# A change to a kernel

A Trainium2 kernel in raw Bass. Each change is traced through the code before it is run; then its result is given, and at the end why.

## The inputs

From the reference program:

~~~python
D_MODEL = 1024
BATCH = 1
SEQ = 512
DEPTH = 2
DEC_BATCH = 1
DEC_SEQ = 32
PAST_LEN = 256
CHUNK = 64
N_META = 16
A_HEADS = 8
A_NOPE = 64
A_ROPE = 32
A_V = 64
A_LORA = 256
ROPE_THETA = 10000.0
B_QHEADS = 8
B_KVHEADS = 2
B_G = B_QHEADS // B_KVHEADS
B_HD = 64
B_WINDOW = 128
B_WCHUNKS = B_WINDOW // CHUNK
C_HEADS = 4
C_DK = 128
C_DV = 256
C_LOWRANK = 16
C_TAU = 16.0
C_BLOCK = 16
D_FF = 4 * D_MODEL
N_BRANCH = 3
Q_BLOCK = 128
EPS = 1e-6
NEG = -1e30
SPLITS = (A_HEADS * A_NOPE, A_HEADS * A_ROPE, A_LORA, A_ROPE,
          B_QHEADS * B_HD, B_KVHEADS * B_HD, B_KVHEADS * B_HD,
          C_HEADS * C_DK, C_HEADS * C_DK, C_HEADS * C_DV, C_LOWRANK, C_HEADS * C_DV,
          N_BRANCH * D_MODEL)
D_IN = sum(SPLITS)
kernel_name = 'hybrid_mla_swa_gla_stream_step'
_drawn_inputs = setup_inputs
def setup_inputs(seed: int = 0) -> dict:
    key = jax.random.key(seed)
    ks = iter(jax.random.split(key, 32))
    def nrm(shape, scale=1.0):
        return scale * jax.random.normal(next(ks), shape, jnp.float32)
    def gain(shape):
        return 1.0 + 0.05 * jax.random.normal(next(ks), shape, jnp.float32)
    win = min(B_WINDOW, PAST_LEN)
    return {
        'x_prompt': nrm((BATCH, SEQ, D_MODEL)),
        'x_sample': nrm((DEC_BATCH, DEC_SEQ, D_MODEL)),
        'cache_A_ckv': nrm((DEPTH, DEC_BATCH, PAST_LEN, A_LORA)),
        'cache_A_krope': nrm((DEPTH, DEC_BATCH, PAST_LEN, A_ROPE)),
        'cache_A_meta_ckv': nrm((DEPTH, DEC_BATCH, N_META, A_LORA)),
        'cache_A_meta_krope': nrm((DEPTH, DEC_BATCH, N_META, A_ROPE)),
        'cache_B_k': nrm((DEPTH, DEC_BATCH, win, B_KVHEADS, B_HD)),
        'cache_B_v': nrm((DEPTH, DEC_BATCH, win, B_KVHEADS, B_HD)),
        'cache_B_meta_k': nrm((DEPTH, DEC_BATCH, N_META, B_KVHEADS, B_HD)),
        'cache_B_meta_v': nrm((DEPTH, DEC_BATCH, N_META, B_KVHEADS, B_HD)),
        'state_C': nrm((DEPTH, DEC_BATCH, C_HEADS, C_DK, C_DV), 0.5),
        'meta_tokens': nrm((N_META, D_MODEL)),
        'g_pre_mix': gain((DEPTH, D_MODEL)),
        'w_in': nrm((DEPTH, D_MODEL, D_IN), D_MODEL ** -0.5),
        'g_kv': gain((DEPTH, A_LORA)),
        'w_uk': nrm((DEPTH, A_LORA, A_HEADS, A_NOPE), A_LORA ** -0.5),
        'w_uv': nrm((DEPTH, A_LORA, A_HEADS, A_V), A_LORA ** -0.5),
        'b_sinks': nrm((DEPTH, B_QHEADS), 0.5),
        'w_alpha': nrm((DEPTH, C_LOWRANK, C_HEADS * C_DK), C_LOWRANK ** -0.5),
        'b_alpha': nrm((DEPTH, C_HEADS * C_DK), 0.1),
        'g_gla': gain((DEPTH, C_DV)),
        'w_up_a': nrm((DEPTH, A_HEADS * A_V, D_MODEL), (A_HEADS * A_V) ** -0.5),
        'w_up_b': nrm((DEPTH, B_QHEADS * B_HD, D_MODEL), (B_QHEADS * B_HD) ** -0.5),
        'w_up_c': nrm((DEPTH, C_HEADS * C_DV, D_MODEL), (C_HEADS * C_DV) ** -0.5),
        'w_out': nrm((DEPTH, D_MODEL, D_MODEL), D_MODEL ** -0.5),
        'g_post_mix': gain((DEPTH, D_MODEL)),
        'g_pre_mlp': gain((DEPTH, D_MODEL)),
        'w_ff1': nrm((DEPTH, D_MODEL, D_FF), D_MODEL ** -0.5),
        'w_ff2': nrm((DEPTH, D_FF, D_MODEL), D_FF ** -0.5),
        'g_post_mlp': gain((DEPTH, D_MODEL)),
    }
def setup_inputs(seed=0):
    import zlib
    import numpy as np
    out = dict(_drawn_inputs(seed))
    spreads = {}
    factors = {'b_sinks': 8.0}
    for name, (base, spread) in spreads.items():
        noise = np.random.default_rng([zlib.crc32(name.encode()), seed]).standard_normal(out[name].shape)
        drawn = base * np.exp(spread * noise) if base else spread * noise
        out[name] = jnp.asarray(drawn.astype(out[name].dtype))
    for name, factor in factors.items():
        out[name] = (out[name] * factor).astype(out[name].dtype)
    return out
~~~

## The kernel

This version passes the check below. Parts that the changes do not touch are left out, as marked.

~~~python
import concourse.bass as bass
from concourse import mybir
from contextlib import ExitStack
import numpy as np
F32 = mybir.dt.float32
F32R = mybir.dt.float32r
ALU = mybir.AluOpType
ACT = mybir.ActivationFunctionType
AX = mybir.AxisListType
P = 128
D = 1024
KD = D // P
SEQ, META, DEC = 512, 16, 32
T = SEQ + META + DEC
# ... lines 15 to 29 left out
META0, SAMP0 = SEQ, SEQ + META
MIXED = META + DEC
CKEYS = PAST + META
NBLK = T // BLK
K_META, K_FRAME = CKEYS + META + DEC, CKEYS + 2 * META + DEC
KCOLS = K_FRAME + SEQ
# ... lines 36 to 86 left out
    def done(self, engine, name=None):
        self.count[engine] += 1
        if name is not None:
            key = engine, self.layer, name
            assert key not in self.seen, key
            self.seen[key] = self.count[engine]
        return 1
    def mark(self, engine, name):
        self.seen[engine, self.layer, name] = self.count[engine]
# ... lines 96 to 99 left out
def build(nc, io, known):
    st = Steps(known)
    ctx = ExitStack()
    with ctx:
# ... lines 104 to 115 left out
        row = 4 * T
# ... lines 117 to 149 left out
        def c_(name, rows=P):
            a, w = CONST[name]
            return const[0:rows, a:a + w]
# ... lines 153 to 157 left out
        def wt(name, shape, dt=F32, off=None):
# ... lines 159 to 163 left out
        kra, _ = wt("kra", [P, T])
        keep = wk["next"]
        state, _ = wt("state", [P, 8, C_DV])
        amat, _ = wt("amat", [P, T])
        ktok, _ = wt("ktok", [P, 6, 128])
        ebl = [wt(f"ebl{i}", [P, T])[0] for i in range(2)]
        cproj = [wt(f"cproj{i}", [P, 6, T])[0] for i in range(2)]
        kend, _ = wt("kend", [P, T])
        bcum = [wt(f"bcum{i}", [P, T])[0] for i in range(2)]
        zlog, _ = wt("zlog", [P, T])
        ztmp, _ = wt("ztmp", [P, T])
        lsig, _ = wt("lsig", [P, T])
        level, _ = wt("level", [P, 2 * SEQ + (SEQ + DEC) + 3 * T + HALF])
# ... lines 177 to 187 left out
        q_cat = at("q_cat", [P, A_HEADS, T], F32, keep)
        oa_raw = at("oa_raw", [P, 4, 2, T], F32, keep)[:, :, 0, :]
        oa_lo = at("oa_lo", [P, 4, 2, T], F32R, keep)[:, :, 0, :]
        oa_hi = at("oa_hi", [P, 4, 2, T], F32R, keep)[:, :, 1, :]
        wk["next"] = keep + 8 * row
        k_cat, k_off = wt("k_cat", [P, A_HEADS, KCOLS])
        qr = at("qr", [P, 2, T], F32, k_off + 6 * 4 * KCOLS)
        qcos = at("qcos", [P, T], F32, k_off + 4 * 4 * KCOLS)
        ckv, _ = wt("ckv", [P, KL, T])
        cct = at("cct", [P, KL, CKEYS], F32, r_x + 4 * row)
        va, _ = wt("va", [P, 4, 512])
        va_48, _ = wt("va_48", [P, 512])
        va_mix, va_cm = va_48[0:MIXED, :], va_48[64:64 + META, :]
        va_c, _ = wt("va_c", [P, 2, 512])
        p_off = wk["next"]
        prob = [wt(f"prob{i}", [P, 1056])[0] for i in range(2)]
# ... lines 204 to 206 left out
        ptf, _ = wt("ptf", [P, 2, 512])
        ptm, _ = wt("ptm", [META, 256])
        stat, _ = wt("stat", [P, 2, 24])
# ... lines 210 to 217 left out
        kb, _ = wt("kb", [P, T])
        vb, _ = wt("vb", [P, T])
        v_own, _ = wt("v_own", [P, 4, 128])
        v_prev, _ = wt("v_prev", [80, 3, 128])
        v_mix, _ = wt("v_mix", [MIXED, 128])
        kb_c, _ = wt("kb_c", [P, WIN + META])
        vb_c, _ = wt("vb_c", [P, 128])
        vb_cm, _ = wt("vb_cm", [META, 128])
        assert wk["next"] <= p_off, (wk["next"], p_off)
        dps = [ctx.enter_context(nc.psum_tensor(f"dense{i}", [P, 512], F32)) for i in range(2)]
        ps = ctx.enter_context(nc.psum_tensor("att", [P, 6, 512], F32))
        S0, S1, M_, T0, T1, O_ = range(6)
        PAIRS = [slice(0, 2), slice(3, 5)]
        pe_done, act_done, dve_done, pool_done = (sem(n) for n in ("pe_done", "act_done", "dve_done", "pool_done"))
# ... lines 232 to 276 left out
        TAIL, TAIL_SELF = {}, 2 * 128 + 4 * (META + DEC) // 2 + DEC // 2
# ... lines 278 to 288 left out
        def program(block):
            H = (slice(0, HALF), slice(HALF, T))
            def A(e, n, layer=None):
                return st.at(e, n, st.layer if layer is None else layer)
# ... lines 293 to 320 left out
                return "dve" if k in (2, 5) else "pool"
            def evac_engine(kind):
                return "act" if kind in ("ck", "cg", "out", "ff1", "vb") else "dve"
# ... lines 324 to 330 stand in the diff
                    for i, u in enumerate(units):
                        plan.append((at_l, ("half", u, 1 - hf)))
                        if i == 0:
                            plan.extend([(l, ("ms", post, hf)), (l, ("norm", post, hf))])
                        if i == LAP - 2:
                            plan.extend([(l, ("ms", pre, hf)), (l, ("tokens", pre, hf))])
            def layer_plan(l):
                order = []
                dn = iter(range(LAP, NU))
                def dense(k=1):
                    for _ in range(k):
                        order.append(("dense", next(dn)))
# ... lines 343 to 396 left out
                order.append(("prep_a", 0))
                for steps in ((1, 2), (3, 4, 5), (10, 11), (6, 7), (8, 9, 12, 13)):
                    dense()
                    if steps[0] == 1:
                        gla_steps((last, "v oc"))
# ... lines 402 to 409 stand in the diff
                order.append(("prep_b", 1))
                dense(2)
                for j in range(len(JOBS["b"]) + 2):
                    order.append(("att", "b", j))
                    dense()
# ... lines 415 to 468 left out
            for l_ in range(DEPTH):
                for u in range(NU):
                    n_ = sum(slot_of[k] == slot_of[l_, u] for k in loads)
# ... lines 472 to 531 left out
                return None
            def sig_free(b, n):
                if b == "c":
                    return (dve_done, A("dve", f"evac {UIDX['up_c', n - 2]} 0 1")) if n >= 2 else (dve_done, A("dve", f"gla out {C_HEADS - 1} 1"))
# ... lines 536 to 550 stand in the diff
                xs = io["x"].rearrange("(k p) t -> p k t", p=P)
                def load_x(hf):
                    for g in range(2):
                        sp.dma_start(x[:, 4 * g:4 * g + 4, H[hf]], xs[:, 4 * g:4 * g + 4, H[hf]]).then_inc(x_loaded[2 * hf + g], 16)
# ... lines 555 to 570 left out
                for l, u in list(slot_of)[LAP:]:
                    if slot_before[l, u] is not None:
                        pl, pu = slot_before[l, u]
                        sp.wait_ge(pe_done, A("pe", f"dense {pu}", pl))
                    if (l, u) in guard_of:
                        gl, gu = guard_of[l, u]
                        sp.wait_ge(pe_done, A("pe", f"dense {gu}", gl))
# ... lines 578 to 589 left out
            def _(pe):
# ... lines 591 to 597 left out
                def dense_unit(u, hfs):
                    kind, n = UNITS[u]
                    nout, kt = outs_of(kind)
# ... lines 601 to 653 left out
                def gla(h, s):
# ... lines 655 to 666 left out
                    if s == "p lev 0":
# ... lines 668 to 674 left out
                        for i, pair in enumerate(PAIR):
                            pe.wait_ge(dve_done, A("dve", f"gla lev {h} {i}"))
                            for n_, m in enumerate(pair):
                                e = level_of(m)
                                rows = 64 if m == 64 else P
                                for sb in range(4):
                                    c0 = 256 * n_ + 64 * sb
                                    late = halves_of(m, e[:, 128 * sb:128 * sb + 128])[1]
                                    mm = pe.matmul(ps[0:rows, PAIR_BANK[i], c0:c0 + 64].rearrange("p (g t) -> p g t", t=m),
                                                   e[:, 128 * sb:128 * sb + rows], late, start=(n_ == 0 and sb == 0), stop=True,
                                                   skip_group_check=True)
                            mm.then_inc(pe_done, st.done("pe", f"gla lev {h} {i}"))
                    if s == "p lev 1":
# ... lines 688 to 707 left out
                        for a, n in ((META0, META), (SAMP0, DEC)):
                            c0 = TAIL_SELF + a - META0
                            mm = pe.matmul(ps[0:n, O_, c0:c0 + n], kk[:, a:a + n], q[:, a:a + n], start=False, stop=True,
                                           skip_group_check=True)
# ... lines 712 to 744 left out
                    if s == "p o":
                        pe.wait_ge(dve_done, A("dve", f"gla state {h}"))
                        for vt in range(2):
                            for sb in range(6):
                                a, n = SUPER[sb]
                                if n == 128:
                                    dst = ps[:, (M_, O_)[vt], a:a + n]
                                else:
                                    dst = ps[:, T1, 48 * vt + a - SEQ:48 * vt + a - SEQ + n]
# ... lines 754 to 816 left out
                def scores(br, j):
                    _, t, i = JOBS[br][j]
                    if br == "a":
                        if j >= 1:
                            pe.wait_ge(dve_done, A("dve", f"a shift {j - 1}"))
                        if j == 0:
                            pe.wait_ge(k_spread, 16 * A_HEADS * (l + 1))
                            for e, name in PREP_A_OVER:
                                pe.wait_ge({"act": act_done, "dve": dve_done, "pool": pool_done}[e], A(e, name))
                        for a in range(2):
# ... lines 827 to 840 stand in the diff
                        else:
                            pe.wait_ge(act_done, A("act", "b vtok"))
                            pe.wait_ge(dve_done, A("dve", "b vtok"))
# ... lines 844 to 846 left out
                        for g in range(B_G):
                            if i < 4:
                                c0 = 208 * (g % 2)
                                qc = slice(128 * i, 128 * i + 128)
                                parts = [(0, 192, kb[r64, 128 * i - 64:128 * i + 128])] if i > 0 else [(64, 128, kb[r64, qc])]
                                parts.append((192, META, kb[r64, META0:SAMP0]))
                                rows = P
                            else:
                                c0 = 192 * (g % 2)
                                qc = slice(META0, T)
                                parts = [(0, WIN + META, kb_c[r64, :]), (WIN + META, MIXED, kb[r64, META0:T])]
                                rows = MIXED
# ... lines 859 to 862 left out
                def turn(br, j):
                    _, t, i = JOBS[br][j]
                    pe.wait_ge(pool_done, A("pool", f"{br} prob {j}"))
                    if j >= 1:
# ... lines 867 to 885 stand in the diff
                                o = 0 if i > 0 else -64
                                c = slice(128 * g, 128 * g + 128)
                                if i > 0:
                                    pe.transpose(ps[0:64, T1, c], pb[:, g, 0:64], c_("ident"))
                                pe.transpose(ps[:, T0, c], pb[:, g, 64 + o:192 + o], c_("ident"))
                                mm = pe.matmul(ps[64:80, T1, c], pb[:, g, 192 + o:208 + o], c_("ident"), start=True, stop=True,
                                               skip_group_check=True)
                            else:
                                idn = const[0:MIXED, 0:MIXED]
# ... lines 895 to 897 left out
                                mm = pe.transpose(ps[0:META, M_, c], pb[0:MIXED, g, 128:144], idn)
                    mm.then_inc(pe_done, st.done("pe", f"{br} turn {j}"))
                def values(br, j):
                    _, t, i = JOBS[br][j]
                    pe.wait_ge(dve_done, A("dve", f"{br} turned {j}"))
# ... lines 903 to 921 stand in the diff
                            dst = ps[64 * t:64 * t + 64, O_, 0:512]
                            pe.matmul(dst, v_own[:, i, hc], ptf[:, 0, :], start=True, stop=False)
                            r = slice(0 if i > 0 else 64, 80)
                            mm = pe.matmul(dst, v_prev[r, max(i - 1, 0), hc], ptf[r, 1, :], start=False, stop=True)
                        else:
                            dst = ps[64 * t:64 * t + 64, O_, 0:192]
# ... lines 928 to 931 left out
                def prep_b(s):
                    if s == 0:
# ... lines 934 to 939 left out
                        for i in range(3):
                            pe.matmul(ps[64:80, T1, 128 * i:128 * i + 128], vb[:, META0:SAMP0], c_("ident"), start=True, stop=True,
                                      skip_group_check=True)
# ... lines 943 to 968 left out
            def _(act):
# ... lines 970 to 979 left out
                def round_tile(dst, src, wait, name):
                    act.wait_ge(*wait)
                    act.activation(dst, src, ACT.Copy).then_inc(act_done, st.done("act", name))
                def link(ins, name=None):
                    ins.then_inc(act_done, st.done("act", name))
                    act.wait_ge(act_done, st.count["act"])
# ... lines 986 to 1042 left out
                def square(u, hf, src):
# ... lines 1044 to 1047 left out
                    dst = nsum[:, 0, H[hf]] if n == 0 else nsum[:, 2, H[i % 2]]
# ... lines 1049 to 1057 left out
                def square_x(which, hf, ready):
                    for k in range(KD):
# ... lines 1060 to 1062 left out
                        dst = nsum[:, 1, H[hf]] if k == 0 else nsum[:, 3, H[k % 2]]
# ... lines 1064 to 1173 left out
                def prep_a(s):
# ... lines 1175 to 1205 left out
                    if s == 0:
# ... lines 1207 to 1210 left out
                        act.activation(rstd[:, :], rstd[:, :], ACT.Exp, scale=-0.5).then_inc(act_done, st.done("act", "c rstd"))
                    if s not in ("square", "load", 0) and prep_evac(s) == "act":
# ... lines 1213 to 1230 left out
                        else:
                            for i, (_, _, n, dst) in enumerate(VA_TILES[s - 10]):
                                act.activation(dst, ps[0:n, pair.start + i, :], ACT.Copy).then_inc(
                                    act_done, st.done("act", f"prep a {s}" if i == len(VA_TILES[s - 10]) - 1 else None))
                def att(br, j):
# ... lines 1236 to 1255 stand in the diff
                for l, step in order:
                    st.layer = l
                    if step[0] in ("dense", "half"):
                        hfs = (0, 1) if step[0] == "dense" else (step[2],)
# ... lines 1260 to 1307 left out
            def _(dve):
                def link(ins, name=None):
                    ins.then_inc(dve_done, st.done("dve", name))
                    dve.wait_ge(dve_done, st.count["dve"])
# ... lines 1312 to 1322 left out
                def evac(u, outs, hfs):
# ... lines 1324 to 1333 left out
                    for o in (range(outs_of(kind)[0]) if outs is None else outs):
                        for hf in hfs:
# ... lines 1336 to 1338 left out
                            if kind.startswith("gate"):
                                dve.wait_ge(act_done, A("act", f"gate ln {u} {hf}"))
                                s = sig[:, n % 2, c]
                                ins = dve.scalar_tensor_tensor(s, src, 0.0, s, ALU.min, ALU.subtract)
# ... lines 1343 to 1368 left out
                            elif kind == "up_c":
# ... lines 1370 to 1372 left out
                                ins = dve.tensor_tensor(y[:, n, c], sig[:, n % 2, c], src, ALU.mult)
                            elif kind in ("up_a", "up_b"):
                                dve.wait_ge(act_done, A("act", f"sig {UIDX['gate_' + kind[-1], n + o]} {hf}"))
                                ins = dve.tensor_tensor(sig[:, o, c], sig[:, o, c], src, ALU.mult)
                            elif kind == "ff2":
# ... lines 1378 to 1382 left out
                                else:
                                    if hf == 0:
                                        dve.wait_ge(dve_done, A("dve", f"evac {UIDX['ff2', n - 8]} 0 1"))
                                    ins = dve.tensor_tensor(facc[:, m, c], facc[:, m, c], src, ALU.add)
# ... lines 1387 to 1446 left out
                def gla(h, s):
# ... lines 1448 to 1457 left out
                    if s.startswith("v lev"):
# ... lines 1459 to 1463 left out
                        for m in PAIR[i]:
                            for (e0, e1), (t0, t1) in spans_of(m):
# ... lines 1466 to 1469 left out
                                ins = dve.tensor_tensor(e_late, e_late, q_late, ALU.mult)
# ... lines 1471 to 1485 left out
                    if s.startswith("v amat"):
# ... lines 1487 to 1513 left out
                        else:
# ... lines 1515 to 1519 left out
                            for a, n in ((META0, META), (SAMP0, DEC)):
                                c0 = TAIL_SELF + a - META0
# ... lines 1522 to 1529 left out
                    if s == "v state":
# ... lines 1531 to 1535 left out
                        for sb in range(6):
                            a, n = SUPER[sb]
                            bank = (S0, S1, T0)[sb // 2]
                            kv = ps[:, bank, 256 * (sb % 2):256 * (sb % 2) + 256]
# ... lines 1540 to 1564 left out
                def prep_a(s):
# ... lines 1566 to 1591 left out
                    if s >= 4 and prep_evac(s) == "dve":
                        pair = prep_pair(s)
                        dve.wait_ge(pe_done, A("pe", f"prep a {s}"))
                        if s < 8:
                            if s == 7:
                                dve.wait_ge(act_done, A("act", "qraw 1"))
                            for a, r in ((0, slice(0, 64)), (1, slice(64, 128))):
# ... lines 1599 to 1601 left out
                                dve.tensor_copy(k_cat[0:64, h, CKEYS:K_META], ps[r, pair.start + 1, 256:256 + MIXED]).then_inc(dve_done, st.done("dve"))
# ... lines 1603 to 1609 left out
                        else:
                            for i, (_, _, n, dst) in enumerate(VA_TILES[s - 10]):
                                dve.tensor_copy(dst, ps[0:n, pair.start + i, :]).then_inc(dve_done, st.done("dve", f"prep a {s}" if i == len(VA_TILES[s - 10]) - 1 else None))
                def att(br, j, up):
# ... lines 1614 to 1620 stand in the diff
                        sm = stat[0:rows, j % 2, :]
                        dve.wait_ge(pe_done, A("pe", f"{br} scores {j}"))
                        if j >= 2:
                            dve.wait_ge(pe_done, A("pe", f"{br} turn {j - 2}"))
                            dve.wait_ge(pool_done, A("pool", f"{br} prob {j - 2}"))
                        elif br == "b":
                            dve.wait_ge(pe_done, A("pe", f"a turn {len(jobs) - 1}"))
                        if br == "a" and i < 4:
                            nf = 128 * (i + 1)
                            c0 = nf if i == 3 else META + nf
                            link(dve.memset(ps[0:CHUNK, S0:S1 + 1, c0 - CHUNK:c0], NEG))
                        if br == "a" and i < 3:
# ... lines 1633 to 1639 stand in the diff
                            dve.tensor_reduce(sm[:, 0:2], ps[:, S0:S1 + 1, 0:nf], AX.X, ALU.max).then_inc(dve_done, st.done("dve"))
                            link(dve.tensor_reduce(sm[:, 2:4], mt, AX.X, ALU.max))
                            link(dve.tensor_tensor(sm[:, 4:6], sm[:, 0:2], sm[:, 2:4], ALU.max))
# ... lines 1643 to 1657 stand in the diff
                                    dist = c_("dist")[:, 208 - nk:208]
                                else:
                                    src = ps[0:rows, S0 + g // 2, 192 * (g % 2):192 * (g % 2) + 192]
                                    dist = c_("dist_s", rows)
                                slope = 2.0 ** -(4 * t + g + 1)
                                dve.scalar_tensor_tensor(pb[0:rows, g, 0:nk], dist, -slope / B_SCALE, src, ALU.mult, ALU.add
                                                         ).then_inc(dve_done, st.done("dve", f"b bias {j}" if g == 3 else None))
                            link(dve.tensor_scalar(pb[0:rows, :, nk], p_("sinks", 4 * t, 4, rows), 1.0 / B_SCALE, None, ALU.mult))
# ... lines 1666 to 1672 stand in the diff
                        jj = j - 1
                        _, t, i = JOBS[br][jj]
                        if jj >= 1:
# ... lines 1676 to 1689 stand in the diff
                            dve.tensor_copy(ptf[r, 1, :], ps[r, T1, :]).then_inc(dve_done, st.done("dve", f"b turned {jj}"))
                        else:
                            dve.tensor_copy(ptf[:, 0, 0:192], ps[:, T0, 0:192]).then_inc(dve_done, st.done("dve"))
                            dve.tensor_copy(ptf[0:MIXED, 1, 0:192], ps[0:MIXED, T1, 0:192]).then_inc(dve_done, st.done("dve"))
                            dve.tensor_copy(ptm[:, 0:192], ps[0:META, M_, 0:192]).then_inc(dve_done, st.done("dve", f"b turned {jj}"))
                    if j >= 2:
                        jj = j - 2
                        _, t, i = JOBS[br][jj]
                        dve.wait_ge(pe_done, A("pe", f"{br} values {jj}"))
# ... lines 1699 to 1704 stand in the diff
                            dve.tensor_copy(ob_raw[r, :, qc], ps[r, O_, 0:4 * w].rearrange("p (g n) -> p g n", g=4)
# ... lines 1706 to 1714 stand in the diff
                        early = order[at_step - 1][1][0] == "att" and UNITS[step[1]][0] in ("up_a", "up_b")
                        evac(step[1], [1] if early else None, (0, 1))
                    elif step[0] == "half":
                        evac(step[1], None, (step[2],))
# ... lines 1719 to 1729 left out
                    elif step[0] == "prep_b":
                        if step[1] == 1:
                            dve.wait_ge(pe_done, A("pe", "b vtok"))
                            dve.tensor_copy(v_prev[:, :, :].rearrange("p a n -> p (a n)"), ps[0:80, T1, 0:384]).then_inc(dve_done, st.done("dve"))
                            dve.tensor_copy(v_mix[:, :], ps[0:MIXED, M_, 0:128]).then_inc(dve_done, st.done("dve", "b vtok"))
# ... lines 1735 to 1745 left out
            def _(pool):
                def link(ins, name=None):
                    ins.then_inc(pool_done, st.done("pool", name))
                    pool.wait_ge(pool_done, st.count["pool"])
# ... lines 1750 to 1787 left out
                def gla(h, s):
                    bc = bcum[h % 2]
                    if s == "v arg 0" and h == 0:
                        pool.wait_ge(dve_done, A("dve", "gla scan 0"))
                        pool.memset(k_rope[:, :], 0.0).then_inc(pool_done, st.done("pool", "rope zero"))
                        pool.memset(amat[:, :], 0.0).then_inc(pool_done, st.done("pool"))
                        link(pool.memset(state[:, 0, :], 0.0), "gla zero")
                    if s.startswith("v arg"):
# ... lines 1796 to 1799 left out
                        for m in PAIR[i]:
                            for (e0, e1), (t0, t1) in spans_of(m):
# ... lines 1802 to 1804 left out
                                pool.tensor_tensor(e_first, ref, b_first, ALU.subtract).then_inc(pool_done, st.done("pool"))
                                ins = pool.tensor_tensor(e_late, b_late, ref, ALU.subtract)
                                done = m == PAIR[i][1] and t1 in (SEQ if m == 32 else T,)
                                ins.then_inc(pool_done, st.done("pool", f"gla arg {h} {i}" if done else None))
                    if s == "v end":
                        if h > 0:
                            pool.wait_ge(pe_done, A("pe", f"gla ktok {h - 1} 1"))
                        for a, w, b in ((0, 128, 4), (META0, META, 1), (SAMP0, DEC, 1)):
                            src = bc[:, a:a + w * b].rearrange("p (b t) -> p b t", b=b)
                            pool.tensor_tensor(kend[:, a:a + w * b].rearrange("p (b t) -> p b t", b=b),
                                               src[:, :, w - 1:w].to_broadcast([P, b, w]), src, ALU.subtract
                                               ).then_inc(pool_done, st.done("pool", f"gla kend {h}" if a == SAMP0 else None))
                def att(br, j):
# ... lines 1818 to 1832 stand in the diff
                        lo_tile(ob_lo[:, :, BLOCKS[i]], ob_raw[:, :, BLOCKS[i]], ob_hi[:, :, BLOCKS[i]], f"ob lo {i}", f"ob hi {i}")
                for l, step in order:
                    st.layer = l
                    if step[0] in ("dense", "half"):
                        evac(step[1], (0, 1) if step[0] == "dense" else (step[2],))
# ... lines 1838 to 1861 left out
    def put(name, value, rows=P):
# ... lines 1863 to 1925 left out
        elif kind in ("up_a", "up_b"):
# ... lines 1927 to 1956 left out
    two = range(DEPTH)
# ... lines 1958 to 1983 left out
    _, known = program(None)
    nc, _ = program(known)
# ... lines 1986 to 1996 left out
~~~

## The check

Each version is built for the chip and then run in the instruction-level simulator with its race detector on. The run must end, and the outputs must be finite and agree with the reference within bounds. A version can fail by a data race, a semaphore race, a deadlock, NaN or inf, wrong values, a read of memory that it has not written, or a refusal by the build. The simulator fills memory that was never written with NaN and refuses most reads of bytes that still belong to an earlier tile.

## Change 1, to the kernel above

~~~diff
--- before.py
+++ after.py
@@ -324,7 +324,7 @@
             plan = []
             U_MIX, V_MLP = [UIDX["out", n] for n in range(KD - LAP, KD)], [UIDX["ff1", n] for n in range(LAP)]
             U_MLP, V_NEXT = [UIDX["ff2", 32 - LAP + n] for n in range(LAP)], list(range(LAP))
-            JOBS = {"a": [("a", t, i) for t in range(4) for i in range(5)], "b": [("b", kv, i) for kv in range(2) for i in range(5)]}
+            JOBS = {"a": [("a", t, i) for t in range(4) for i in range(4)], "b": [("b", kv, i) for kv in range(2) for i in range(5)]}
             jobs = JOBS["a"]
             def lap(l, post, pre, first, second):
                 for hf, (at_l, units) in enumerate((first, second)):
@@ -402,8 +402,7 @@
                     order.extend([("prep_a", s) for s in steps])
                 for j in range(len(JOBS["a"]) + 2):
                     order.append(("att", "a", j))
-                    if j not in (5, 10, 15, 21):
-                        dense()
+                    dense()
                 dense(2)
                 order.append(("prep_b", 0))
                 dense(2)
@@ -536,15 +535,17 @@
                 if b == "a" and n < 2:
                     return dve_done, A("dve", f"evac {UIDX['up_c', n + 6]} 0 1")
                 return pool_done, A("pool", f"y a {n + 6}" if n < 2 else f"y {b} {n - 2}")
+            def tiles_of(br, i):
+                return (0, 4) if br == "a" and i == 0 else (i,)
             def key_count(br, i):
                 if br == "a":
                     return 128 * (i + 1) + META if i < 4 else 320
                 return (144 if i == 0 else 208) if i < 4 else 192
-            def prob_view(br, j):
-                _, t, i = JOBS[br][j]
+            def prob_view(br, j, i):
                 nk = key_count(br, i)
                 if br == "a":
-                    return prob[j % 2][:, 0:2 * nk].rearrange("p (a n) -> p a n", a=2)
+                    c0 = 2 * key_count("a", 0) if i == 4 else 0
+                    return prob[j % 2][:, c0:c0 + 2 * nk].rearrange("p (a n) -> p a n", a=2)
                 return prob[j % 2][:, 0:4 * (nk + 1)].rearrange("p (a n) -> p a n", a=4)
             @block.sync
             def _(sp):
@@ -827,14 +828,14 @@
                             h = 2 * t + a
                             if i < 3:
                                 mm = pe.matmul(ps[:, S0 + a, 0:META + 128 * (i + 1)], q_cat[:, h, 128 * i:128 * i + 128],
-                                               k_cat[:, h, K_META:K_FRAME + 128 * (i + 1)], start=True, stop=True)
-                            elif i == 3:
+                                               k_cat[:, h, K_META:K_FRAME + 128 * (i + 1)], start=True, stop=True, skip_group_check=True)
+                            else:
                                 pe.matmul(ps[:, S0 + a, 0:SEQ], q_cat[:, h, 384:SEQ], k_cat[:, h, K_FRAME:KCOLS], start=True, stop=True)
                                 mm = pe.matmul(ps[:, M_, META * a:META * a + META], q_cat[:, h, 384:SEQ], k_cat[:, h, K_META:K_FRAME],
                                                start=(a == 0), stop=True, skip_group_check=True)
-                            else:
-                                mm = pe.matmul(ps[0:MIXED, S0 + a, 0:K_META], q_cat[:, h, META0:T], k_cat[:, h, 0:K_META],
-                                               start=True, stop=True)
+                            if i == 0:
+                                mm = pe.matmul(ps[0:MIXED, S0 + a, 144:144 + K_META], q_cat[:, h, META0:T], k_cat[:, h, 0:K_META],
+                                               start=False, stop=True, skip_group_check=True)
                     else:
                         if j >= 1:
                             pe.wait_ge(dve_done, A("dve", f"b bias {j - 1}"))
@@ -867,19 +868,19 @@
                         pe.wait_ge(dve_done, A("dve", f"{br} turned {j - 1}"))
                     if j >= 2:
                         pe.wait_ge(dve_done, A("dve", f"{br} o {j - 2}"))
-                    pb = prob_view(br, j)
+                    pb = prob_view(br, j, i)
                     if br == "a":
                         for a in range(2):
-                            if i < 4:
-                                for kt in range(i + 1):
-                                    pe.transpose(ps[:, T0 + a, 128 * kt:128 * kt + 128], pb[:, a, META + 128 * kt:META + 128 * kt + 128],
-                                                 c_("ident"))
-                                mm = pe.transpose(ps[0:META, O_, 256 + 128 * a:384 + 128 * a],
-                                                  pb[:, a, 0:META], c_("ident"))
-                            else:
+                            for kt in range(i + 1):
+                                pe.transpose(ps[:, T0 + a, 128 * kt:128 * kt + 128], pb[:, a, META + 128 * kt:META + 128 * kt + 128],
+                                             c_("ident"))
+                            mm = pe.transpose(ps[0:META, O_, 256 + 128 * a:384 + 128 * a],
+                                              pb[:, a, 0:META], c_("ident"))
+                            if i == 0:
+                                pm = prob_view(br, j, 4)
                                 idn = const[0:MIXED, 0:MIXED]
                                 for n_, (c0, w) in enumerate(((0, 128), (128, 128), (CKEYS, MIXED), (PAST, META))):
-                                    mm = pe.transpose(ps[0:w, T0 + a, 48 * n_:48 * n_ + 48], pb[0:MIXED, a, c0:c0 + w], idn)
+                                    mm = pe.transpose(ps[0:w, T0 + a, 128 + 48 * n_:176 + 48 * n_], pm[0:MIXED, a, c0:c0 + w], idn)
                     else:
                         for g in range(B_G):
                             if i < 4:
@@ -903,19 +904,20 @@
                     if j >= 1:
                         pe.wait_ge(dve_done, A("dve", f"{br} o {j - 1}"))
                     if br == "a":
-                        w = 128 if i < 4 else MIXED
-                        if i < 4:
-                            parts = [(va[:, kt, :], lambda a, kt=kt: ptf[:, a, 128 * kt:128 * kt + 128]) for kt in range(i + 1)]
-                            parts.append((va_mix[0:META, :], lambda a: ptm[:, 128 * a:128 * a + 128]))
-                        else:
-                            parts = [(va_c[:, 0, :], lambda a: ptf[:, a, 0:48]), (va_c[:, 1, :], lambda a: ptf[:, a, 48:96]),
-                                     (va_mix[:, :], lambda a: ptf[0:MIXED, a, 96:144]),
-                                     (va_cm[:, :], lambda a: ptf[64:64 + META, a, 144:192])]
-                        for n_, (v, pt) in enumerate(parts):
-                            for a in range(2):
-                                hc = slice(64 * (2 * t + a), 64 * (2 * t + a) + 64)
-                                mm = pe.matmul(ps[64 * a:64 * a + 64, O_, 0:w], v[:, hc], pt(a),
-                                               start=(n_ == 0), stop=(n_ == len(parts) - 1))
+                        for tile in tiles_of(br, i)[::-1]:
+                            c = slice(0, 128) if tile < 4 else slice(128, 128 + MIXED)
+                            if tile < 4:
+                                parts = [(va[:, kt, :], lambda a, kt=kt: ptf[:, a, 128 * kt:128 * kt + 128]) for kt in range(i + 1)]
+                                parts.append((va_mix[0:META, :], lambda a: ptm[:, 128 * a:128 * a + 128]))
+                            else:
+                                parts = [(va_c[:, 0, :], lambda a: ptf[:, a, 128:176]), (va_c[:, 1, :], lambda a: ptf[:, a, 176:224]),
+                                         (va_mix[:, :], lambda a: ptf[0:MIXED, a, 224:272]),
+                                         (va_cm[:, :], lambda a: ptf[64:64 + META, a, 272:320])]
+                            for n_, (v, pt) in enumerate(parts):
+                                for a in range(2):
+                                    hc = slice(64 * (2 * t + a), 64 * (2 * t + a) + 64)
+                                    mm = pe.matmul(ps[64 * a:64 * a + 64, O_, c], v[:, hc], pt(a),
+                                                   start=(n_ == 0), stop=(n_ == len(parts) - 1), skip_group_check=True)
                     else:
                         hc = slice(64 * t, 64 * t + 64)
                         if i < 4:
@@ -1236,20 +1238,21 @@
                     n = len(JOBS[br])
                     if j < n:
                         _, t, i = JOBS[br][j]
-                        pb = prob_view(br, j)
-                        nk = key_count(br, i)
-                        rows = P if i < 4 else MIXED
-                        act.wait_ge(dve_done, A("dve", f"{br} shift {j}"))
                         k = 2 if br == "a" else 4
-                        w = nk if br == "a" else nk + 1
                         sc = A_SCALE if br == "a" else B_SCALE
-                        for a in range(k):
-                            act.activation(pb[0:rows, a, 0:w], pb[0:rows, a, 0:w], ACT.Exp, scale=sc,
-                                           accum_out=stat[0:rows, j % 2, 8 + a:9 + a]
-                                           ).then_inc(act_done, st.done("act", f"{br} exp {j}" if a == k - 1 else None))
-                    if br == "a" and j >= 6 and (j - 6) % 5 == 0:
-                        t = (j - 6) // 5
-                        round_tile(oa_hi[:, t, :], oa_raw[:, t, :], (dve_done, A("dve", f"a o {5 * t + 4}")), f"oa hi {t}")
+                        for tile in tiles_of(br, i):
+                            act.wait_ge(dve_done, A("dve", f"{br} shift {j} {tile}"))
+                            pb = prob_view(br, j, tile)
+                            w = pb.shape[2]
+                            rows = P if tile < 4 else MIXED
+                            s0 = 10 if br == "a" and tile == 4 else 8
+                            for a in range(k):
+                                act.activation(pb[0:rows, a, 0:w], pb[0:rows, a, 0:w], ACT.Exp, scale=sc,
+                                               accum_out=stat[0:rows, j % 2, s0 + a:s0 + a + 1]
+                                               ).then_inc(act_done, st.done("act", f"{br} exp {j} {tile}" if a == k - 1 else None))
+                    if br == "a" and j >= 5 and (j - 5) % 4 == 0:
+                        t = (j - 5) // 4
+                        round_tile(oa_hi[:, t, :], oa_raw[:, t, :], (dve_done, A("dve", f"a o {4 * t + 3}")), f"oa hi {t}")
                     if br == "b" and j >= 7:
                         i = j - 7
                         round_tile(ob_hi[:, :, BLOCKS[i]], ob_raw[:, :, BLOCKS[i]], (dve_done, A("dve", f"b o {j - 2}")), f"ob hi {i}")
@@ -1614,7 +1617,7 @@
                     n = len(JOBS[br])
                     if j < n:
                         _, t, i = JOBS[br][j]
-                        pb = prob_view(br, j)
+                        pb = prob_view(br, j, i)
                         nk = key_count(br, i)
                         k = 2 if br == "a" else 4
                         rows = P if i < 4 else MIXED
@@ -1633,7 +1636,9 @@
                             link(dve.tensor_reduce(sm[:, 4:6], ps[:, S0:S1 + 1, 0:nk], AX.X, ALU.max))
                             mx = sm[:, 4:6].rearrange("p (a n) -> p a n", n=1)
                             dve.tensor_tensor(pb[:, :, :], ps[:, S0:S1 + 1, 0:nk], mx.to_broadcast([P, 2, nk]), ALU.subtract
-                                              ).then_inc(dve_done, st.done("dve", f"a shift {j}"))
+                                              ).then_inc(dve_done, st.done("dve", f"a shift {j} {i}"))
+                            if i > 0:
+                                st.mark("dve", f"a shift {j}")
                         elif br == "a" and i == 3:
                             nf = nk - META
                             mt = ps[0:rows, M_, 0:32].rearrange("p (a n) -> p a n", a=2)
@@ -1643,15 +1648,19 @@
                             mx = sm[:, 4:6].rearrange("p (a n) -> p a n", n=1)
                             dve.tensor_tensor(pb[:, :, META:nk], ps[:, S0:S1 + 1, 0:nf], mx.to_broadcast([P, 2, nf]), ALU.subtract).then_inc(dve_done, st.done("dve"))
                             dve.tensor_tensor(pb[:, :, 0:META], mt, mx.to_broadcast([P, 2, META]), ALU.subtract
-                                              ).then_inc(dve_done, st.done("dve", f"a shift {j}"))
-                        elif br == "a":
+                                              ).then_inc(dve_done, st.done("dve", f"a shift {j} {i}"))
+                            st.mark("dve", f"a shift {j}")
+                        if br == "a" and i == 0:
+                            pb = prob_view(br, j, 4)
+                            rows = MIXED
+                            sm = stat[0:rows, j % 2, :]
                             ms = c_("mask_s", MIXED).rearrange("p (a n) -> p a n", a=1).to_broadcast([MIXED, 2, 320])
-                            link(dve.tensor_tensor(pb[0:rows, :, :], ps[0:rows, S0:S1 + 1, 0:320], ms, ALU.add))
-                            link(dve.tensor_reduce(sm[:, 4:6], pb[0:rows, :, :], AX.X, ALU.max))
-                            mx = sm[:, 4:6].rearrange("p (a n) -> p a n", n=1)
+                            link(dve.tensor_tensor(pb[0:rows, :, :], ps[0:rows, S0:S1 + 1, 144:464], ms, ALU.add), f"a shift {j}")
+                            link(dve.tensor_reduce(sm[:, 6:8], pb[0:rows, :, :], AX.X, ALU.max))
+                            mx = sm[:, 6:8].rearrange("p (a n) -> p a n", n=1)
                             dve.tensor_tensor(pb[0:rows, :, :], pb[0:rows, :, :], mx.to_broadcast([rows, 2, 320]), ALU.subtract
-                                              ).then_inc(dve_done, st.done("dve", f"a shift {j}"))
-                        else:
+                                              ).then_inc(dve_done, st.done("dve", f"a shift {j} 4"))
+                        elif br == "b":
                             for g in range(4):
                                 if i < 4:
                                     src = ps[:, S0 + g // 2, 208 * (g % 2) + 208 - nk:208 * (g % 2) + 208]
@@ -1666,7 +1675,7 @@
                             link(dve.tensor_reduce(sm[:, 4:8], pb[0:rows, :, :], AX.X, ALU.max))
                             mx = sm[:, 4:8].rearrange("p (a n) -> p a n", n=1)
                             dve.tensor_tensor(pb[0:rows, :, :], pb[0:rows, :, :], mx.to_broadcast([rows, 4, nk + 1]), ALU.subtract
-                                              ).then_inc(dve_done, st.done("dve", f"b shift {j}"))
+                                              ).then_inc(dve_done, st.done("dve", f"b shift {j} {i}"))
                     if up is not None:
                         evac(up, [0], (0, 1))
                     if 1 <= j <= n:
@@ -1676,14 +1685,12 @@
                             dve.wait_ge(pe_done, A("pe", f"{br} values {jj - 1}"))
                         dve.wait_ge(pe_done, A("pe", f"{br} turn {jj}"))
                         if br == "a":
-                            if i < 4:
-                                nf = 128 * (i + 1)
-                                dve.tensor_copy(ptf[:, :, 0:nf], ps[:, T0:T1 + 1, 0:nf]).then_inc(dve_done, st.done("dve"))
-                                dve.tensor_copy(ptm[:, 0:256], ps[0:META, O_, 256:512]).then_inc(dve_done, st.done("dve", f"a turned {jj}"))
-                            else:
-                                dve.tensor_copy(ptf[:, :, 0:96], ps[:, T0:T1 + 1, 0:96]).then_inc(dve_done, st.done("dve"))
-                                dve.tensor_copy(ptf[0:MIXED, :, 96:144], ps[0:MIXED, T0:T1 + 1, 96:144]).then_inc(dve_done, st.done("dve"))
-                                dve.tensor_copy(ptf[64:64 + META, :, 144:192], ps[0:META, T0:T1 + 1, 144:192]).then_inc(dve_done, st.done("dve", f"a turned {jj}"))
+                            nf = 224 if i == 0 else 128 * (i + 1)
+                            dve.tensor_copy(ptf[:, :, 0:nf], ps[:, T0:T1 + 1, 0:nf]).then_inc(dve_done, st.done("dve"))
+                            if i == 0:
+                                dve.tensor_copy(ptf[0:MIXED, :, 224:272], ps[0:MIXED, T0:T1 + 1, 224:272]).then_inc(dve_done, st.done("dve"))
+                                dve.tensor_copy(ptf[64:64 + META, :, 272:320], ps[0:META, T0:T1 + 1, 272:320]).then_inc(dve_done, st.done("dve"))
+                            dve.tensor_copy(ptm[:, 0:256], ps[0:META, O_, 256:512]).then_inc(dve_done, st.done("dve", f"a turned {jj}"))
                         elif i < 4:
                             dve.tensor_copy(ptf[:, 0, :], ps[:, T0, :]).then_inc(dve_done, st.done("dve"))
                             r = slice(0 if i > 0 else 64, 80)
@@ -1699,6 +1706,8 @@
                         qc = slice(128 * i, 128 * i + 128) if i < 4 else slice(META0, T)
                         w = 128 if i < 4 else MIXED
                         if br == "a":
+                            if i == 0:
+                                dve.tensor_copy(oa_raw[:, t, META0:T], ps[:, O_, 128:128 + MIXED]).then_inc(dve_done, st.done("dve"))
                             dve.tensor_copy(oa_raw[:, t, qc], ps[:, O_, 0:w]).then_inc(dve_done, st.done("dve", f"a o {jj}"))
                         else:
                             r = slice(64 * t, 64 * t + 64)
@@ -1706,9 +1715,13 @@
                                             ).then_inc(dve_done, st.done("dve", f"b o {jj}"))
                     if j < n:
                         k = 2 if br == "a" else 4
-                        sm = stat[0:P if JOBS[br][j][2] < 4 else MIXED, j % 2, :]
-                        dve.wait_ge(act_done, A("act", f"{br} exp {j}"))
-                        dve.reciprocal(sm[:, 12:12 + k], sm[:, 8:8 + k]).then_inc(dve_done, st.done("dve", f"{br} rsum {j}"))
+                        i = JOBS[br][j][2]
+                        for tile in tiles_of(br, i):
+                            s0 = 2 if br == "a" and tile == 4 else 0
+                            sm = stat[0:P if tile < 4 else MIXED, j % 2, :]
+                            dve.wait_ge(act_done, A("act", f"{br} exp {j} {tile}"))
+                            dve.reciprocal(sm[:, 12 + s0:12 + s0 + k], sm[:, 8 + s0:8 + s0 + k]
+                                           ).then_inc(dve_done, st.done("dve", f"{br} rsum {j} {tile}"))
                 for at_step, (l, step) in enumerate(order):
                     st.layer = l
                     if step[0] == "dense":
@@ -1818,15 +1831,18 @@
                     n = len(JOBS[br])
                     if j < n:
                         _, t, i = JOBS[br][j]
-                        pb = prob_view(br, j)
                         k = 2 if br == "a" else 4
-                        rows = P if i < 4 else MIXED
-                        w = pb.shape[2]
-                        pool.wait_ge(dve_done, A("dve", f"{br} rsum {j}"))
-                        rs = stat[0:rows, j % 2, 12:12 + k].rearrange("p (a n) -> p a n", n=1).to_broadcast([rows, k, w])
-                        pool.tensor_tensor(pb[0:rows, :, :], pb[0:rows, :, :], rs, ALU.mult).then_inc(pool_done, st.done("pool", f"{br} prob {j}"))
-                    if br == "a" and j >= 6 and (j - 6) % 5 == 0:
-                        t = (j - 6) // 5
+                        for tile in tiles_of(br, i):
+                            pool.wait_ge(dve_done, A("dve", f"{br} rsum {j} {tile}"))
+                            pb = prob_view(br, j, tile)
+                            w = pb.shape[2]
+                            rows = P if tile < 4 else MIXED
+                            s0 = 14 if br == "a" and tile == 4 else 12
+                            rs = stat[0:rows, j % 2, s0:s0 + k].rearrange("p (a n) -> p a n", n=1).to_broadcast([rows, k, w])
+                            pool.tensor_tensor(pb[0:rows, :, :], pb[0:rows, :, :], rs, ALU.mult
+                                               ).then_inc(pool_done, st.done("pool", f"{br} prob {j}" if tile == tiles_of(br, i)[-1] else None))
+                    if br == "a" and j >= 5 and (j - 5) % 4 == 0:
+                        t = (j - 5) // 4
                         lo_tile(oa_lo[:, t, :], oa_raw[:, t, :], oa_hi[:, t, :], f"oa lo {t}", f"oa hi {t}")
                     if br == "b" and j >= 7:
                         i = j - 7
~~~

### Trace

1. Hunks in order:
- JOBS["a"] goes from 20 jobs to 16.
- The skip of `dense()` at 5, 10, 15, 21 goes.
- `tiles_of` is added; `prob_view` takes `i` and puts tile 4 at a column offset.
- `scores`: S0/S1 take the mixed tile at 144:464.
- `turn`: T0/T1 take it at 128:320.
- `values`: O_ takes it at 128:176.
- Scalar: exp per tile, stat 10:12 for tile 4, and `oa hi` at new j.
- Vector: tile-4 shift with stat 6:8, split names and `st.mark`, the `ptf` copies, an extra `oa_raw` copy, and a reciprocal per tile (14:16).
- Pool: product per tile, `oa lo` at new j.

2. Sizes: T=560, MIXED=48. The printed uses give PAST=256 and CKEYS=272, so K_META=320, K_FRAME=336, KCOLS=848. Mixed scores are 320 wide, matching key_count 320.

3. Dense count. Before: 22 att steps less 4 skips is 18. After: 16+2=18 steps, each with one dense. The `dn` iterator is consumed equally. Could a unit now come before what it needs? Unit k of the phase sits after att k; the old place of unit 17 was after att 20, before the old `oa lo 3` at att 21. Had unit 17 been an up_a unit, TensorE would have needed a result issued later, so it was not one. The same holds for `early`: DVE's evac inside att 17 precedes `a o 15`, which would cycle only for an up_a unit. No cycle follows.

4. Prob columns. Job with i=0: tile 0 takes 0:288; tile 4 takes 288:928, under 1056. i=3 takes 2*528=1056, as before. For "b" the offset branch is not reached. Reuse: DVE waits `turn j-2` and `prob j-2` before writing; `prob` is attached to the last tile, so its count covers both products.

5. Scores, job 0. The first matmul with start=True writes 0:144 over 128 rows and clears bits in the whole bank across four quadrants. The second, start=False, writes rows 0:48 of 144:464. Does it add to stale data? The Trainium skill's PSUM page says such a write overwrites where the bit is clear, and bits at 144:464 were just cleared. The end, 464, fits one bank of 512 columns. The next job begins with start=True again. Job 3 takes the `else`, correct as i is only 0..3.

6. NEG memset for i=0: c0=144, so columns 80:144 rows 0:64; it does not reach 144. Tile 0 reduces and subtracts 0:144. Tile 4 then adds the mask from 144:464, rows 0:48: one PSUM input and one SBUF input, legal. `link` separates the add, the reduce into 6:8 and the subtraction.

7. Can scores j+1 overwrite S0/S1 early? They wait `a shift {j}`. For i=0 this name is on the mask add, after which DVE no longer reads S banks. For i=1,2,3 `st.mark` records the count after the last shift. For i=3 that shift also covers the M_ read. Ordered.

8. Scalar: `a shift 0 0` then two exps, `a shift 0 4` then two exps on rows 0:48. Both names exist: the f-string with i=0 and the literal 4. For b, `b shift {j} {i}` agrees with tiles_of giving (i,). Width by `pb.shape[2]` is nk for a, nk+1 for b, as before. While exp works on 0:288, DVE writes 288:928: disjoint bytes. The stat sets 8:10/10:12 and 12:14/14:16 are disjoint; DVE's maxima use 4:6/6:8. Reuse by job j+2 follows DVE's wait on Pool's `prob j`, which itself waited on every `rsum` of j.

9. DVE ends a step by waiting `exp j 0` and `exp j 4`; neither exp waits on anything DVE does later. No cycle. The reciprocal's s0=2 reads 10:12 and writes 14:16; Pool reads 14:16 for tile 4. Match.

10. Turn, job 0: frame transpose to T0+a 0:128, meta to O_ 256:512 rows 0:16, mixed to 128:176, 176:224, 224:272 (48 rows), 272:320 (16 rows). Sources 0:128, 128:256, 272:320, 256:272 stay within 320. A transpose clears bits but nothing here is accumulating. DVE copies 0:224 on all rows: every piece there has 128 rows written. Then 224:272 rows 0:48, and 272:320 rows 0:16 into partitions 64:80. No unwritten byte is read. The name `a turned` is on the final `ptm` copy.

11. Values, job 0: tile 4 first, four parts into O_ 128:176, contraction ranges 128, 128, 48, and 64:80 matching `va_cm`. Then tile 0, two parts into 0:128. Tile 0's start=True clears bits of the bank, but tile 4's group is complete and data stays. a=0 and a=1 use partitions 0:64 and 64:128, different quadrants, so interleaving them is harmless. Had tile 4 been interleaved with tile 0 the sum would break; the tile loop is outermost.

12. O_ bank collision between PE and DVE: `turn j` waits `o j-2` and `turned j-1`; `values j` waits `turned j` and `o j-1`. DVE issues the mixed copy before the frame copy carrying `a o`, so the count covers both reads.

13. `oa_raw[:, t]` lies on q_cat head 2t, and `oa_hi[:, t]` on head 2t+1. Does the moved META0:T write destroy queries still needed? Those columns are read only by scores of job 4t, both heads, and `o 4t` follows `values 4t`. Frame columns of i=1..3 are untouched until their own jobs. `oa hi` waits `a o {4t+3}`: j=5,9,13,17 give t=0..3 and jobs 3,7,11,15, the last of each pair. At j=17 DVE produces `a o 15` (jj=15). At j=5 Scalar issues exp 5 before the rounding, so DVE's wait is not blocked. Pool's conditions match.

14. Changeover to b: DVE waits `a turn {len(jobs)-1}`, now 15, an existing name. Lines 844-846 and the Pool and SP waits on the overlays of k_cat are left out; no printed wait uses a removed job number.

15. Weighing: job counts, names, columns and PSUM bits all agree. The riskiest new access is the start=False write at 144:464, closed by the same-bank start=True over all 128 rows just before it; next is the early `oa_raw` write on q_cat, closed by job 4t being the only reader of those columns. The forecast is that the version passes.

Verdict before the run: it passes the check (chance of passing: 88 in 100).

### Result

The version failed with a data race.

~~~text
PsumBankConflict: PSUM bank conflict (core 0): PE WRITE(att) and the earlier PE WRITE(att) both use PSUM bank 7, partitions 0-31, and nothing orders them: the earlier instruction is PE instruction #2137 and engine PE is only synchronized with PE instructions through #2074. PSUM collision: two Tensor Engine matmuls from different row tiles (stationary operands at SBUF partitions 64 and 0, tiling mode 32x64) write the same PSUM bank quadrant (partitions 0-63 and 0-63) without ordering. The PE array runs different row tiles of one tiling mode concurrently; on trn2 this is NRT error 1004 (PSUM_COLLISION) at 4 or more fp32 columns per matmul and silently wrong sums at 1-2 columns.
Prior Instruction I-3272 :  PE Matmult out=[dt.float32@att_set+2688:[[3072, 64], [1, 48]]] in=[dt.float32@ptf_146_set+65808:[[1024, 16], [1, 48]], dt.float32@va_48_140_set+32768:[[512, 16], [1, 64]]] start_tensor_calc=False stop_tensor_calc=True tile_size=(32, 64) tile_position=(64, 0) 
Current Instruction I-3276 :  PE Matmult out=[dt.float32@att_set+2560:[[3072, 64], [1, 128]]] in=[dt.float32@ptm_147_set:[[256, 16], [1, 128]], dt.float32@va_48_140_set:[[512, 16], [1, 64]]] start_tensor_calc=False stop_tensor_calc=True tile_size=(32, 64) tile_position=(0, 0) 
~~~

## Trying a fix

The message names two TensorE writes to bank 7, the `O_` bank. Prior I-3272 is the `va_cm` part for a=0: 16 rows from partition 64, tile position (64, 0), columns from 2688 = 5*512+128. Current I-3276 is tile 0's `ptm` part: position (0, 0), columns from 2560. Both have tile size (32, 64) and write partitions 0-63. Only I-3273 to I-3275 lie between, and no wait. Formerly these parts belonged to different jobs, and `a o {j - 1}` ordered them; `for tile in tiles_of(br, i)[::-1]` joined them. The repair chosen here makes TensorE see tile 4 complete before tile 0. Reversing the tiles only reverses the pair, so a wait after tile 4 is used. Elsewhere, b values 0 follow `a values 15` through Vector's waits.

~~~diff
--- before.py
+++ after.py
@@ -919,4 +919,7 @@
                                     mm = pe.matmul(ps[64 * a:64 * a + 64, O_, c], v[:, hc], pt(a),
                                                    start=(n_ == 0), stop=(n_ == len(parts) - 1), skip_group_check=True)
+                            if tile == 4:
+                                mm.then_inc(pe_done, st.done("pe"))
+                                pe.wait_ge(pe_done, st.count["pe"])
                     else:
                         hc = slice(64 * t, 64 * t + 64)
~~~

The increment sits on the last `va_cm` matmul, and matmuls complete in program order, so the wait covers both halves before tile 0 starts. It waits only on work already issued, so it cannot form a cycle. `st.done("pe")` moves every later count alike in both passes; the closing matmul keeps its own increment. Eight increments are added over two layers. The remaining risk is a fault later in the run, at an overlay or guard in a left-out line. Chance of passing: 85 in 100.

The patched version passed the check.

The run confirms that the wait after tile 4 orders the reported pair for the check; the patched version was not run on a chip. It cures the fault and keeps the merged jobs. The wait also holds tile 0's `va[:, kt, :]` matmuls, although of the reported pair only the `ptm` part needs it.

## Why change 1 failed

The deciding rule is on the Trainium skill's PSUM page: TensorE writes from different row tiles of one tiling mode may not enter one bank quadrant together, and software has to order them. Disjoint columns do not help.

The page measures status 1004 for such writes, but two 128-row matmuls stand between these two; whether the reported pair overlaps on a chip was not tested.

The trace in hindsight. Step 11 went wrong. It listed "contraction ranges 128, 128, 48, and 64:80", noted that tile 0 follows in the same bank, and closed on `start=True` bits and on output quadrants for a=0 against a=1. It never compared row tiles across the two groups with a fixed: `ptf[64:64 + META, a, 272:320]` starts at partition 64 and `lambda a: ptm[:, 128 * a:128 * a + 128]` at 0. Those lines show the pair before any run.

Step 12, on `O_` collisions, asked only about TensorE against Vector. It cited the wait on `o j-1` without noticing that merging the jobs removes that wait from between the mixed tile's and a frame tile's values.

Step 3 inferred that unit 17 "was not one" from the old order, as the unit numbers are not printed; the inference stands, and the patched version keeps the new order and passes. Because steps 11 and 12 missed the row tiles, step 15 ranked the wrong access as riskiest and forecast a pass.

To carry over. When a merge or any other change leaves two matmul groups in one PSUM bank without a wait between them, list each operand's start partition and row count across both groups. Look for different row tiles of one tiling mode writing one quadrant, and for a wait that separates them.
